# A change to a kernel

A Trainium2 kernel in raw Bass for eight cores. Each change is traced through the code before it is run; then its result is given, and at the end why.

## The inputs

From the reference program:

~~~python
D_MODEL = 1024
BATCH = 1
SEQ = 512
DEPTH = 1
N_META = 16
BLOCK_Q = 128
EPS = 1e-6
ROPE_THETA = 10000.0
ATT_HEADS = 8
Q_LORA = 256
KV_LORA = 128
QK_NOPE = 64
QK_ROPE = 32
V_HEAD = 64
D_ATT = ATT_HEADS * V_HEAD
D_CONV = D_MODEL - D_ATT
CONV_WIDTH = 3
D_MIX = D_ATT + D_CONV
IN_COLS = Q_LORA + KV_LORA + QK_ROPE + 3 * D_CONV
PEER_HEADS = 8
N_KEYS = 128
N_EXPERTS = N_KEYS * N_KEYS
D_KEY = 256
PEER_TOPK = 16
PEER_BLOCK = 64
kernel_name = 'hymba_mla_shortconv_peer_layer'
_drawn_inputs = setup_inputs
def setup_inputs(seed: int = 0) -> dict:
    key = jax.random.key(seed)
    ks = jax.random.split(key, 24)
    f32 = jnp.float32
    def nrm(k, shape, scale):
        return jax.random.normal(k, shape, f32) * scale
    def gain(k, shape):
        return 1.0 + 0.02 * jax.random.normal(k, shape, f32)
    return {
        'x': nrm(ks[0], (BATCH, SEQ, D_MODEL), 1.0),
        'meta_tokens': nrm(ks[1], (N_META, D_MODEL), 1.0),
        'norm1_g': gain(ks[2], (DEPTH, D_MODEL)),
        'w_in': nrm(ks[3], (DEPTH, D_MODEL, IN_COLS), D_MODEL ** -0.5),
        'q_norm_g': gain(ks[4], (DEPTH, Q_LORA)),
        'w_uq': nrm(ks[5], (DEPTH, Q_LORA, ATT_HEADS * (QK_NOPE + QK_ROPE)), Q_LORA ** -0.5),
        'kv_norm_g': gain(ks[6], (DEPTH, KV_LORA)),
        'w_ukv': nrm(ks[7], (DEPTH, KV_LORA, ATT_HEADS * (QK_NOPE + V_HEAD)), KV_LORA ** -0.5),
        'conv_w': nrm(ks[8], (DEPTH, CONV_WIDTH, D_CONV), CONV_WIDTH ** -0.5),
        'conv_b': nrm(ks[9], (DEPTH, D_CONV), 0.01),
        'attn_out_g': gain(ks[10], (DEPTH, D_ATT)),
        'conv_out_g': gain(ks[11], (DEPTH, D_CONV)),
        'w_out': nrm(ks[12], (DEPTH, D_MIX, D_MODEL), D_MIX ** -0.5),
        'norm2_g': gain(ks[13], (DEPTH, D_MODEL)),
        'peer_w_query': nrm(ks[14], (DEPTH, D_MODEL, PEER_HEADS * D_KEY), D_MODEL ** -0.5),
        'peer_keys1': nrm(ks[15], (DEPTH, N_KEYS, D_KEY // 2), (D_KEY // 2) ** -0.5),
        'peer_keys2': nrm(ks[16], (DEPTH, N_KEYS, D_KEY // 2), (D_KEY // 2) ** -0.5),
        'peer_u': nrm(ks[17], (DEPTH, N_EXPERTS, D_MODEL), D_MODEL ** -0.5),
        'peer_v': nrm(ks[18], (DEPTH, N_EXPERTS, D_MODEL), PEER_HEADS ** -0.5),
        'final_g': gain(ks[19], (D_MODEL,)),
    }
def setup_inputs(seed=0):
    import zlib
    import numpy as np
    out = dict(_drawn_inputs(seed))
    spreads = {}
    factors = {'q_norm_g': 3.458,
     'conv_b': 4.998,
     'attn_out_g': 9.913,
     'conv_out_g': 10.423,
     'norm2_g': 9.596,
     'final_g': 8.05}
    for name, (base, spread) in spreads.items():
        noise = np.random.default_rng([zlib.crc32(name.encode()), seed]).standard_normal(out[name].shape)
        drawn = base * np.exp(spread * noise) if base else spread * noise
        out[name] = __import__('jax').numpy.asarray(drawn.astype(out[name].dtype))
    for name, factor in factors.items():
        out[name] = (out[name] * factor).astype(out[name].dtype)
    return out
~~~

## The kernel

This version passes the check below. Parts that the changes do not touch are left out, as marked.

~~~python
from contextlib import ExitStack
import concourse.bass as bass
import numpy as np
from concourse import mybir
CORES = 8
D = 1024
T = 512
META = 16
L = T + META
TOK = T // CORES
HALO = 2
OWN = TOK + HALO
QUAD = 32
KD = D // 128
EPS = 1e-6
HEADS, NOPE, ROPE, VDIM = 8, 64, 32, 64
QL, KVL = 256, 128
DC = 512
CONV_W = 3
NK = 128
TOPK = 16
PAIRS = HEADS // 2
SCALE = float(NOPE + ROPE) ** -0.5
NEG = -3.0e38
MASKED = -1.0e30
KTILES = 5
MT = 64
XPAD = T + 64
HALF_D = D // 2
PART_D = HALF_D // 2
WARM_UP = 4
FIRST = QL + KVL + ROPE
CONV_PARTS = 4
WIDE = 4
NCAND = WIDE * TOPK + (TOPK - WIDE) * 4
VAR_X, VAR_OWN, VAR_HALO, VAR_C, VAR_Q = 0, KTILES, KTILES + 1, KTILES + 2, 2 * KTILES + 2
NVAR = VAR_Q + 1
PART = 8
PARTS = TOPK // PART
ROWS = PAIRS * TOPK
SLOTS = 14
TAIL = 4
WSLOTS = 6
V_G1, V_GQ, V_GKV, V_GA, V_GC, V_G2 = 0, 8, 10, 11, 15, 19
V_CW, V_CB, V_ID = 27, 39, 43
NGAINS = V_ID
V_PAIR, V_IOTA, V_ONE = V_ID + 128, V_ID + 256, V_ID + 384
NSMALL = V_ONE + 1
GROUPS = [(a, a + PART) for a in range(0, ROWS - PART, PART)]
GROUPS += [(ROWS - PART, ROWS - TAIL), (ROWS - TAIL, ROWS)]
def row_at(n):
    return n // TOPK, n % TOPK
def group_at(n):
    first, last = GROUPS[n]
    return first // TOPK, slice(first % TOPK, (last - 1) % TOPK + 1)
def landed(n):
    return 16 * (n // SLOTS + 1)
def build_program(nc):
    f32, f32r, u32 = mybir.dt.float32, mybir.dt.float32r, mybir.dt.uint32
    ALU, ACT, AX = mybir.AluOpType, mybir.ActivationFunctionType, mybir.AxisListType
    def dram(name, shape):
        return nc.dram_tensor(name, shape, f32, kind="ExternalInput").ap()
# ... lines 63 to 72 left out
    y_d = nc.dram_tensor("y", (128, HALF_D), f32, kind="ExternalOutput").ap()
    ctx = ExitStack()
    with ctx:
        def sb(stack, name, shape, dt=f32):
            return stack.enter_context(nc.sbuf_tensor(name, shape, dt))
        small = sb(ctx, "small_t", [128, NSMALL])
        limit = sb(ctx, "limit_t", [128, 2, KTILES])
        ident, pair_sum = small[:, V_ID:V_ID + 128], small[:, V_PAIR:V_PAIR + 128]
# ... lines 81 to 86 left out
        keys = sb(ctx, "keys_t", [128, 2, NK])
        h1 = sb(ctx, "h1", [128, HALF_D])
        hT = sb(ctx, "hT", [128, KD, TOK])
        junk = sb(ctx, "junk", [128, KTILES * 128])
        ss2 = sb(ctx, "ss2", [128, 3])
        table = sb(ctx, "table", [128, 1])
        q_sb = sb(ctx, "q_sb", [128, 2, 128])
        qT = sb(ctx, "qT", [128, 2, 128])
# ... lines 95 to 117 left out
        wq = [sb(ctx, "wq0", [128, KD, DC])]
# ... lines 119 to 169 left out
        Q = [ctx.enter_context(nc.psum_tensor(f"Q{i}", [128, 1024], f32)) for i in range(4)]
        def bank(i, half):
            return Q[i][:, 512 * half:512 * half + 512]
        def across(i):
            return Q[i][:, :].rearrange("p (h n) -> p h n", h=2)[:, :, 0:L // 2]
        meta = slice(MT, MT + META)
        def lat_bank(i):
            return bank(0, 1) if i % 2 else bank(3, 0)
        hT_bank, key_bank = (bank(3, 0), bank(0, 1)), (bank(3, 1), bank(1, 1))
        def halves(columns):
            return columns.rearrange("p (h n) -> p h n", h=2)
        def sem(name):
            return ctx.enter_context(nc.semaphore(name))
        gains_loaded, small_loaded, own_loaded, keys_gain_loaded = (
            sem("gains_loaded"), sem("small_loaded"), sem("own_loaded"), sem("keys_gain_loaded"))
# ... lines 185 to 213 left out
        h1_ready, h1_turned, hT_ready, ss2_ready, ss2_paired, root2_ready, inv2_ready = (
            sem("h1_ready"), sem("h1_turned"), sem("hT_ready"), sem("ss2_ready"), sem("ss2_paired"), sem("root2_ready"), sem("inv2_ready"))
        x2_done = sem("x2_done")
        query_done, query_ready, query_turned, queryT_ready, keys_scored, scores_read = (
            sem("query_done"), sem("query_ready"), sem("query_turned"), sem("queryT_ready"), sem("keys_scored"), sem("scores_read"))
# ... lines 219 to 227 left out
        def _(sp):
# ... lines 229 to 235 left out
            def load_conv(n, h):
                ks = slice(KD // CONV_PARTS * h, KD // CONV_PARTS * (h + 1))
                sp.dma_start(w_conv[n][:, ks, :], wconv_d[n][:, ks, :]).then_inc(wconv_loaded[n][h], 16)
            load_conv(0, 0)
            load_conv(1, 0)
# ... lines 241 to 255 left out
            sp.dma_start(own[:, :], own_d).then_inc(own_loaded, 16)
            sp.dma_start(keys[:, :, :], keys_d).then_inc(keys_gain_loaded, 16)
            sp.dma_start(gain_halves[:, :], gain_d).then_inc(keys_gain_loaded, 16)
            sp.dma_start(wq[0][:, :, :], wq_d[0]).then_inc(wq_loaded[0], 16)
            sp.wait_ge(gates_done, 2)
            for n in range(1, PAIRS):
                sp.dma_start(wq[n][:, :, :], wq_d[n]).then_inc(wq_loaded[n], 16)
            sp.wait_ge(y_ready, 2)
            sp.dma_start(y_d, y_sb[:, :]).then_inc(y_stored, 16)
            sp.wait_ge(y_stored, 16)
        @block.tensor
        def _(pe):
            def parts_of(ap):
                return ap.rearrange("p a b r -> p (a b r)").bitcast(f32)
            def mm(out, lhsT, rhs, start, stop):
                return nc.tensor.matmul(out, lhsT, rhs, start=start, stop=stop)
# ... lines 272 to 299 left out
            last.then_inc(stats_done, 1)
            def conv_cu(ks):
                for k in ks:
                    for n in range(2):
                        pe.wait_ge(wconv_loaded[n][k // (KD // CONV_PARTS)], 16)
                        last = mm(bank(3, 0)[TOK * n:TOK * (n + 1), :], x[:, k, HALO:OWN], w_conv[n][:, k, :], k == 0, k == KD - 1)
                if k == KD - 1:
                    last.then_inc(gates_done, 1)
            def conv_b(ks):
                for k in ks:
                    pe.wait_ge(wconv_loaded[2][k // (KD // CONV_PARTS)], 16)
                    for a in (0, QUAD):
                        mm(bank(3, 1)[a:a + QUAD, :], x[:, k, HALO + a:HALO + a + QUAD], w_conv[2][:, k, :], k == 0, k == KD - 1)
                    for n in range(2):
                        a = TOK + QUAD * n
                        last = mm(bank(3, 1)[a:a + QUAD, :], x[:, k, 0:QUAD], w_conv[n][:, k, :], k == 0, k == KD - 1)
                if k == KD - 1:
                    last.then_inc(gates_done, 1)
            def turn_gates(n):
                pe.wait_ge(gates_taken, n + 1)
                for j in range(4):
                    last = nc.tensor.transpose(bank(3, n)[:, 128 * j:128 * (j + 1)], gates[:, n, 128 * j:128 * (j + 1)], ident)
                last.then_inc(gates_turned, 1)
# ... lines 323 to 328 left out
            for t in range(4):
                last = nc.tensor.transpose(bank(1, 0)[:, 128 * t:128 * (t + 1)], c_nat[:, t, :], ident)
            last.then_inc(c_turned, 1)
            pe.wait_ge(wuq_loaded, 16)
# ... lines 333 to 339 left out
            for t in range(4):
                nc.tensor.transpose(bank(0, 0)[:, 128 * t:128 * (t + 1)], parts_of(k_parts[:, t]), ident)
            nc.tensor.transpose(bank(0, 1)[:, 0:META], c_nat[meta, 4, :], ident[meta, meta])
            nc.tensor.transpose(bank(0, 1)[:, META:2 * META], parts_of(k_parts[meta, 4]), ident[meta, meta]).then_inc(k_turned, 1)
            conv_cu(range(2, 3))
            pe.wait_ge(q_copied, 1)
            for j in range(4):
                last = nc.tensor.transpose(bank(3, 1)[:, TOK * j:TOK * (j + 1)], q_nope[:, 128 * j:128 * (j + 1)], ident[0:TOK, 0:TOK])
            last.then_inc(q_turned, 1)
            conv_cu(range(3, 4))
            pe.wait_ge(wuk_limit_loaded, 32)
            pe.wait_ge(q_nopeT_ready, 1)
            for i in range(PAIRS):
                last = mm(bank(2, 0)[:, 128 * i:128 * (i + 1)], w_uk[:, i, :], q_nopeT[:, i].rearrange("p a t -> p (a t)"), True, True)
            last.then_inc(q_lat_done, 1)
            conv_cu(range(4, 5))
            pe.wait_ge(q_rotated, 1)
            for h in range(HEADS):
                last = nc.tensor.transpose(bank(2, 1)[:, TOK * h:TOK * (h + 1)], parts_of(q_parts[TOK:, h]), ident[TOK:, TOK:])
            last.then_inc(qr_turned, 1)
            def scores(i):
# ... lines 361 to 363 left out
                if i >= 2:
                    pe.wait_ge(max_ready, i - 1)
                cols = slice(128 * i, 128 * (i + 1))
                parts = [slice(n * L // 2, (n + 1) * L // 2) for n in range(2)]
                for n in range(2):
                    mm(bank(i % 2, n)[:, 0:L // 2], q_lat[:, cols], cT[:, parts[n]], True, False)
                if i == 0:
                    pe.wait_ge(q_ropeT_ready, 1)
                for n in range(2):
                    last = mm(bank(i % 2, n)[:, 0:L // 2], q_ropeT[:, cols], k_ropeT[:, parts[n]], False, True)
                last.then_inc(scores_done, 1)
            def turn_probs(i):
                pe.wait_ge(probs_ready, i + 1)
                if i:
                    pe.wait_ge(pT_ready, i)
                else:
                    pe.wait_ge(q_lat_ready, 1)
                for t in range(4):
                    nc.tensor.transpose(bank(2, 0)[:, 128 * t:128 * (t + 1)], probs[:, i % 2, 128 * t:128 * (t + 1)], ident)
                mm(bank(2, 1)[meta, 0:128], probs[:, i % 2, T:L], ident, True, True).then_inc(turned, 1)
            scores(0)
            scores(1)
# ... lines 386 to 396 left out
            for i in range(PAIRS // 2):
                pe.wait_ge(pT_ready, 2 * i + 2)
                if i == 0:
                    pe.wait_ge(z_ready, 1)
                else:
                    pe.wait_ge(max_ready, 3)
                cols = slice(256 * i, 256 * (i + 1))
                for t in range(4):
                    mm(lat_bank(i)[:, 0:256], c_nat[:, t, :], pT[:, t, cols], t == 0, False)
                mm(lat_bank(i)[:, 0:256], c_nat[meta, 4, :], pT_meta[meta, cols], False, True).then_inc(lat_done, 1)
                if i == 0:
                    turn_gates(1)
            def mix_squares(n, to):
                pe.wait_ge(mix_squared, n + 1)
                for a in (0, TOK):
                    last = mm(to[a:a + TOK, 0:1], mixed_sum[:, n, :], ones, True, True)
                last.then_inc(mix_stat, 1)
            def out_conv(js):
                pe.wait_ge(wout_loaded[1], 16)
                pe.wait_ge(mix_ready, 1)
                for j in js:
                    for half in range(2):
                        last = mm(bank(1, 0)[64 * half:64 * half + 64, :], mixed_g[:, 0, j, :], w_out[1][:, j, HALF_D * half:HALF_D * (half + 1)],
                                  j == 0, j == 3)
                if j == 3:
                    last.then_inc(mix_done, 1)
            pe.wait_ge(max_ready, 4)
            out_conv(range(0, 2))
            pe.wait_ge(wuv_loaded, 16)
            pe.wait_ge(lat_ready, PAIRS // 2)
            for h in range(HEADS):
                a = 64 * (h % 2)
                last = mm(bank(0, 0)[a:a + 64, TOK * (h // 2):TOK * (h // 2 + 1)], w_uv[:, VDIM * h:VDIM * (h + 1)],
                          o_lat[:, TOK * h:TOK * (h + 1)], True, True)
            last.then_inc(att_done, 1)
            mix_squares(0, bank(1, 1))
            out_conv(range(2, 4))
            def out_attention(part, js):
                pe.wait_ge(wout_loaded[0], 16)
                pe.wait_ge(mix_ready, 2)
                for j in js:
                    for half in range(2):
                        at = HALF_D * half + PART_D * part
                        last = mm(bank(2, part)[64 * half:64 * half + 64, 0:PART_D], mixed_g[:, 1, j, :], w_out[0][:, j, at:at + PART_D], j == 0, j == 3)
                if j == 3:
                    last.then_inc(mix_done, 1)
            def turn_stream(part):
                pe.wait_ge(h1_ready, part + 1)
                for j in range(2):
                    at = PART_D * part + 128 * j
                    last = nc.tensor.transpose(hT_bank[part][:, 128 * j:128 * (j + 1)], h1[:, at:at + 128], ident)
                last.then_inc(h1_turned, 1)
            out_attention(0, range(0, 2))
            mix_squares(1, bank(3, 1))
            out_attention(0, range(2, 4))
            out_attention(1, range(0, 3))
            turn_stream(0)
            out_attention(1, range(3, 4))
            turned_ks = [a + 2 * part + j for part in range(2) for j in range(2) for a in (0, 4)]
            def query(p, side, ks):
                pe.wait_ge(wq_loaded[p], 16)
                if p:
                    pe.wait_ge(query_ready, 2 * (p - 1) + side + 1)
                for n in ks:
                    k = turned_ks[n]
                    if p == 0:
                        pe.wait_ge(hT_ready, n // 4 + 1)
                    for hh in range(2):
                        at = 256 * hh + 128 * side
                        last = mm(bank(2, side)[64 * hh:64 * hh + 64, 0:128], hT[:, k, :], wq[p][:, k, at:at + 128], n == 0, n == KD - 1)
                if n == KD - 1:
                    last.then_inc(query_done, 1)
            def turn_query(p, side):
                pe.wait_ge(query_ready, 2 * p + side + 1)
                if p == 1:
                    pe.wait_ge(final_ready, 1)
                nc.tensor.transpose(bank(3, 0)[:, 128 * side:128 * (side + 1)], q_sb[:, side, :], ident).then_inc(query_turned, 1)
            def score_keys(p, side):
                pe.wait_ge(queryT_ready, 2 * p + side + 1)
                if p:
                    pe.wait_ge(scores_read, p)
                mm(key_bank[side][:, 0:128], qT[:, side, :], keys[:, side, :], True, True).then_inc(keys_scored, 1)
            def search(p):
                query(p, 0, range(0, KD // 2))
                if p == 0:
                    turn_stream(1)
                    query(p, 1, range(0, KD // 4))
                    pe.wait_ge(ss2_ready, 1)
                    mm(bank(3, 1)[:, 0:1], pair_sum, ss2[:, 0:1], True, True).then_inc(ss2_paired, 1)
                query(p, 0, range(KD // 2, KD))
                query(p, 1, range(KD // 4 if p == 0 else 0, KD // 2))
                pe.wait_ge(keys_gain_loaded, 32)
                turn_query(p, 0)
                query(p, 1, range(KD // 2, 3 * KD // 4))
                score_keys(p, 0)
                query(p, 1, range(3 * KD // 4, KD))
                turn_query(p, 1)
                score_keys(p, 1)
            search(0)
            for k in range(KD):
                for a in (0, TOK):
                    last = mm(Q[0][a:a + TOK, 128 * k:128 * (k + 1)], hT[:, k, :], ident, True, True)
            last.then_inc(x2_done, 1)
            for half in range(2):
                a = 64 * half
                mm(bank(1, 0)[a:a + 64, :], ident[a:a + 64, a:a + 64], h1[a:a + 64, :], True, False)
            pe.wait_ge(keys_gain_loaded, 32)
            mm(bank(3, 0), gain_halves[:, HALF_D:], gain_halves[:, 0:HALF_D], True, True).then_inc(final_spread, 1)
            def keep_warm(cols):
                mm(bank(2, 1)[:, 0:cols], ident, final_gain[:, 0:cols], True, True)
            def add_rows(n):
                for i in range(*GROUPS[n]):
                    pe.wait_ge(diag_ready, i + 1)
                    if i < ROWS - TAIL:
                        pe.wait_ge(row_loaded[i % SLOTS], landed(i))
                    else:
                        pe.wait_ge(tail_loaded[i - ROWS + TAIL], 16)
                    for half in range(2):
                        a = 64 * half
                        at = D + HALF_D * half
                        last = mm(bank(1, 0)[a:a + 64, :], w_diag[:, i % WSLOTS, :], ring[:, i % SLOTS, at:at + HALF_D], False, i == ROWS - 1)
                    last.then_inc(v_added, 1)
            search(1)
            for n in range(len(GROUPS)):
                add_rows(n)
                if n < 2:
                    search(n + 2)
                if n == len(GROUPS) - 2:
                    for _ in range(2):
                        keep_warm(HALF_D)
            pe.wait_ge(out_squared, 1)
            mm(bank(2, 0)[:, 0:1], pair_sum, ss2[:, 1:2], True, True).then_inc(out_paired, 1)
        @block.scalar
        def _(sc):
            def act(to, src, f, **kw):
                return nc.scalar.activation(to, src, f, **kw)
            def bring_table(f):
                act(table[:, :], eps[:, :], f)
# ... lines 535 to 545 left out
            for t in range(KTILES - 1):
                at = (KVL + ROPE) * (t % 3)
                act(junk[:, 128 * t:128 * t + KVL], bank(0, t // 3)[:, at:at + KVL], ACT.Square, accum_out=sums[:, t:t + 1])
            act(junk[MT:, T:T + KVL], bank(2, 1)[MT:, 0:KVL], ACT.Square, accum_out=sums[MT:, KTILES - 1:KTILES]).then_inc(kv_squared, 1)
            sc.wait_ge(var_ready, 1)
            act(root[:, :], var[:, :], ACT.Sqrt).then_inc(root_ready, 1)
            sc.wait_ge(inv_ready, 1)
            act(cqn[:, :], bank(1, 0)[0:TOK, 0:QL], ACT.Copy, scale=inv[0:TOK, VAR_Q:VAR_Q + 1]).then_inc(cqn_ready, 1)
            bring_table(ACT.Exp)
            sc.wait_ge(gains_loaded, 16)
            sc.wait_ge(cq_turned, 1)
            for j in range(2):
                last = act(cqT[:, j, :], bank(3, 1)[:, TOK * j:TOK * (j + 1)], ACT.Copy, scale=small[:, V_GQ + j:V_GQ + j + 1])
            last.then_inc(cqT_ready, 1)
            sc.wait_ge(c_turned, 1)
            act(cT[:, 0:T], bank(1, 0), ACT.Copy).then_inc(cT_ready, 1)
            sc.wait_ge(q_done, 1)
            act(q_nope[:, :], bank(2, 0)[0:TOK, :], ACT.Copy).then_inc(q_copied, 1)
            sc.wait_ge(q_turned, 1)
            for a in range(2):
                rows = slice(NOPE * a, NOPE * (a + 1))
                last = act(q_nopeT[rows, :, a, :], bank(3, 1)[rows, 0:PAIRS * TOK].rearrange("p (i t) -> p i t", t=TOK), ACT.Copy)
            last.then_inc(q_nopeT_ready, 1)
            sc.wait_ge(q_rope_ready, 1)
            act(q_parts[TOK:, :, 0], q_rot[TOK:, 2].unsqueeze(2).broadcast_to([TOK, HEADS, 2, ROPE]), ACT.Copy).then_inc(q_high_ready, 1)
            def take_gates(n):
                sc.wait_ge(gates_done, n + 1)
                act(gates[:, n, :], bank(3, n), ACT.Copy, scale=inv[:, VAR_OWN + n:VAR_OWN + n + 1]).then_inc(gates_taken, 1)
            sc.wait_ge(q_lat_done, 1)
            act(q_lat[:, :], bank(2, 0), ACT.Copy, scale=small[:, V_GKV:V_GKV + 1]).then_inc(q_lat_ready, 1)
            def exponentiate(i):
                sc.wait_ge(max_ready, i + 1)
                if i >= 2:
                    sc.wait_ge(turned, i - 1)
                act(probs[:, i % 2], shifted[:, i % 2], ACT.Exp, bias=row_neg[:, i:i + 1], scale=SCALE,
                    accum_out=row_sum[:, i:i + 1]).then_inc(exp_ready, 1)
            def copy_turned(i):
                sc.wait_ge(turned, i + 1)
                act(pT[:, :, 128 * i:128 * (i + 1)], bank(2, 0).rearrange("p (j q) -> p j q", j=4), ACT.Copy)
                act(pT_meta[meta, 128 * i:128 * (i + 1)], bank(2, 1)[meta, 0:128], ACT.Copy).then_inc(pT_ready, 1)
            exponentiate(0)
            exponentiate(1)
            take_gates(0)
            copy_turned(0)
            exponentiate(2)
            copy_turned(1)
            exponentiate(3)
            bring_table(ACT.Sqrt)
            copy_turned(2)
            take_gates(1)
            copy_turned(3)
            for i in range(PAIRS // 2):
                sc.wait_ge(lat_done, i + 1)
                act(o_lat[:, 256 * i:256 * (i + 1)], lat_bank(i)[:, 0:256], ACT.Copy, scale=small[:, V_GKV:V_GKV + 1]).then_inc(lat_ready, 1)
            for n in range(2):
                if n:
                    sc.wait_ge(mix_ready, 2)
                    act(mixed_sq[:, 1], bank(0, 0)[:, 0:4 * TOK].rearrange("p (j t) -> p j t", j=4), ACT.Square).then_inc(att_squared, 1)
                sc.wait_ge(mix_var, n + 1)
                act(stat_m[:, n, 1:2], stat_m[:, n, 0:1], ACT.Sqrt).then_inc(mix_root, 1)
            sc.wait_ge(h1_ready, 2)
            act(junk[:, 0:HALF_D], h1[:, :], ACT.Square, accum_out=ss2[:, 0:1]).then_inc(ss2_ready, 1)
            sc.wait_ge(ss2_paired, 1)
            sc.wait_ge(constants_set, 1)
            act(ss2[:, 2:3], bank(3, 1)[:, 0:1], ACT.Sqrt, bias=eps[:, :], scale=1.0 / D).then_inc(root2_ready, 1)
            def take_query(p):
                for side in range(2):
                    n = 2 * p + side
                    sc.wait_ge(query_done, n + 1)
                    if n == 0:
                        sc.wait_ge(inv2_ready, 1)
                    if p:
                        sc.wait_ge(query_turned, n - 1)
                    act(q_sb[:, side, :], bank(2, side)[:, 0:128], ACT.Copy, scale=ss2[:, 2:3]).then_inc(query_ready, 1)
                    sc.wait_ge(query_turned, n + 1)
                    if p:
                        sc.wait_ge(keys_scored, n - 1)
                    act(qT[:, side, :], bank(3, 0)[:, 128 * side:128 * (side + 1)], ACT.Copy).then_inc(queryT_ready, 1)
            def gate_of(p):
                sc.wait_ge(chosen, PARTS * (p + 1))
                act(gate[:, p, :], best[:, p, :], ACT.Exp, bias=neg_best[:, p:p + 1], accum_out=gate_sum[:, p:p + 1]).then_inc(gate_exp, 1)
            def gelu_of(n):
                p, part = group_at(n)
                sc.wait_ge(part_dotted, n + 1)
                act(acts[:, p, part], dots[:, p, part], ACT.Gelu_apprx_tanh, scale=ss2[:, 2:3]).then_inc(gelu_ready, 1)
            def diag_of(n):
                sc.wait_ge(weight_ready, n + 1)
                for i in range(*GROUPS[n]):
                    p, j = row_at(i)
                    if i >= WSLOTS:
                        sc.wait_ge(v_added, i - WSLOTS + 1)
                    act(w_diag[:, i % WSLOTS, :], stacked_ident, ACT.Copy, scale=weight[:, p, j:j + 1]).then_inc(diag_ready, 1)
            take_query(0)
            sc.wait_ge(final_spread, 1)
            act(final_gain[:, :], bank(3, 0), ACT.Copy).then_inc(final_ready, 1)
            gate_of(0)
            take_query(1)
            for n in range(len(GROUPS)):
                gelu_of(n)
                diag_of(n)
                if n < 2:
                    take_query(n + 2)
                if n < 3:
                    gate_of(n + 1)
            bring_table(ACT.Sqrt)
            sc.wait_ge(v_added, ROWS)
            act(junk[:, 0:HALF_D], bank(1, 0), ACT.Square, accum_out=ss2[:, 1:2]).then_inc(out_squared, 1)
            sc.wait_ge(out_paired, 1)
            act(ss2[:, 0:1], bank(2, 0)[:, 0:1], ACT.Sqrt, bias=eps[:, :], scale=1.0 / D).then_inc(out_root, 1)
            sc.wait_ge(out_inv, 1)
            act(y_sb[:, PART_D:], y_gained[:, PART_D:], ACT.Copy, scale=ss2[:, 2:3]).then_inc(y_ready, 1)
        @block.gpsimd
        def _(pool):
            for n in range(ROWS - TAIL):
                p, j = row_at(n)
                if n == 0:
                    pool.wait_ge(top_chosen, 1)
                elif n == 1 or j % PART == 0:
                    pool.wait_ge(chosen, n // PART + 1)
                if n >= SLOTS:
                    pool.wait_ge(v_added, n - SLOTS + 1)
                nc.gpsimd.indirect_dma_start(ring[:, n % SLOTS, :], None, experts_d,
                                             bass.IndirectOffsetOnAxis(ap=expert[:, p, j:j + 1], axis=0)).then_inc(row_loaded[n % SLOTS], 16)
            halves_d = experts_d.rearrange("e (h d) -> (e h) d", h=2)
            pool.wait_ge(halves_ready, 1)
            for h in range(2):
                for i in range(TAIL):
                    n = ROWS - TAIL + i
                    if h == 0:
                        pool.wait_ge(v_added, n - SLOTS + 1)
                    nc.gpsimd.indirect_dma_start(ring[:, n % SLOTS, D * h:D * (h + 1)], None, halves_d,
                                                 bass.IndirectOffsetOnAxis(ap=half_row[:, h, i:i + 1], axis=0)).then_inc(
                                                     tail_loaded[i] if h else row_loaded[n % SLOTS], 16)
        @block.vector
        def _(dve):
            steps = [0]
            V = nc.vector
            def chain(ins):
                steps[0] += 1
                ins.then_inc(dve_step, 1)
                dve.wait_ge(dve_step, steps[0])
            def vec(at, j=0):
                return small[:, at + j:at + j + 1]
            V.memset(eps[:, :], EPS).then_inc(constants_set, 1)
            V.memset(junk[:, 0:512], 0.0).then_inc(constants_set, 1)
# ... lines 691 to 697 left out
            for k in range(KD):
                dve.wait_ge(sq_ready, k + 1)
                V.tensor_scalar(x[:, k, 0:L], x[:, k, 0:L], vec(V_G1, k), None, ALU.mult).then_inc(x_ready, 1)
                if k:
                    if k >= 2:
                        dve.wait_ge(sq_added, k - 1)
                    last = V.tensor_tensor(total[:, 0:L], sq[:, 0] if k == 1 else total[:, 0:L], sq[:, k % 2], ALU.add)
                    last.then_inc(sq_added if k < KD - 1 else total_ready, 1)
            dve.wait_ge(stats_done, 1)
            chain(V.tensor_scalar(var[:, 0:VAR_C], bank(1, 1)[:, 0:VAR_C], 1.0 / D, EPS, ALU.mult, ALU.add))
            chain(V.tensor_scalar(eps_var[:, :], var[:, 0:KTILES + 1], EPS, None, ALU.mult))
            dve.wait_ge(cq_squared, 1)
            dve.wait_ge(kv_squared, 1)
# ... lines 711 to 716 left out
            HR = ROPE // 2
            raw_keys = [(slice(0, 128), 0, 3, bank(0, 0)), (slice(0, 128), 3, 4, bank(0, 1)), (slice(MT, 128), 4, 5, bank(2, 1))]
            for p, a, b, src in raw_keys:
                src = src[p, 0:(KVL + ROPE) * (b - a)].rearrange("p (t f) -> p t f", f=KVL + ROPE)[:, :, 0:KVL]
# ... lines 721 to 740 left out
            def block_keys(tiles):
                for t in tiles:
                    n = 128 if t < KTILES - 1 else META
                    chain(V.tensor_scalar(mask[:, 128 * t:128 * t + n], iota[:, 0:n], limit[:, 0, t:t + 1], MASKED, ALU.is_gt, ALU.mult))
                    last = V.scalar_tensor_tensor(mask[:, 128 * t:128 * t + n], iota[:, 0:n], limit[:, 1, t:t + 1], mask[:, 128 * t:128 * t + n],
                                                  ALU.is_lt, ALU.mult)
                chain(last)
# ... lines 748 to 760 left out
            def maximum(i):
                dve.wait_ge(scores_done, i + 1)
                if i >= 2:
                    dve.wait_ge(exp_ready, i - 1)
                chain(V.tensor_tensor_reduce(out=halves(shifted[:, i % 2]), in0=across(i % 2), in1=halves(mask[:, :]), scale=1.0, scalar=NEG,
                                             op0=ALU.add, op1=ALU.max, accum_out=row_max[:, i:i + 1]))
                V.tensor_scalar(row_neg[:, i:i + 1], row_max[:, i:i + 1], -SCALE, None, ALU.mult).then_inc(max_ready, 1)
            def normalise(i):
                dve.wait_ge(exp_ready, i + 1)
                chain(V.reciprocal(row_inv[:, i:i + 1], row_sum[:, i:i + 1]))
                V.tensor_scalar(probs[:, i % 2], probs[:, i % 2], row_inv[:, i:i + 1], None, ALU.mult).then_inc(probs_ready, 1)
            maximum(0)
            maximum(1)
# ... lines 774 to 795 left out
            chain(V.tensor_tensor(zT[:, :, 0:HALO], z_c[:, :, 0:HALO], bcu[:, :, TOK + QUAD:TOK + QUAD + HALO], ALU.mult))
            def over_halo(at):
                return small[:, at:at + 4].unsqueeze(2).broadcast_to([128, 4, HALO])
            for n in range(CONV_W):
                last = V.tensor_tensor(first_taps[:, n], zT[:, :, n:n + HALO], over_halo(V_CW + 4 * n), ALU.mult)
# ... lines 801 to 805 left out
            def add_squares(n):
                V.tensor_reduce(mixed_sum[:, n, :], mixed_sq[:, n].rearrange("p j t -> p t j"), AX.X, ALU.add).then_inc(mix_squared, 1)
            def with_gain(n, src, gain):
                V.tensor_tensor(mixed_g[:, n], src, small[:, gain:gain + 4].unsqueeze(2).broadcast_to([128, 4, TOK]), ALU.mult).then_inc(mix_ready, 1)
# ... lines 810 to 813 left out
            def mix(n, stat_bank):
                dve.wait_ge(mix_stat, n + 1)
                V.tensor_scalar(stat_m[:, n, 0:1], stat_bank[:, 0:1], 1.0 / DC, EPS, ALU.mult, ALU.add).then_inc(mix_var, 1)
                dve.wait_ge(mix_root, n + 1)
                chain(V.reciprocal(stat_m[:, n, 2:3], stat_m[:, n, 1:2]))
# ... lines 819 to 827 left out
            for part in range(2):
                dve.wait_ge(mix_done, part + 2)
                at = slice(PART_D * part, PART_D * (part + 1))
                V.scalar_tensor_tensor(h1[:, at], bank(2, part)[:, 0:PART_D], stat_m[:, 1, 2:3], h1[:, at], ALU.mult, ALU.add).then_inc(h1_ready, 1)
                dve.wait_ge(h1_turned, part + 1)
                js = slice(2 * part, 2 * part + 2)
                hT_k = hT[:, :, :].rearrange("p (a j) t -> p j a t", a=2)[:, js]
                g2_k = small[:, V_G2:V_G2 + KD].rearrange("p (a j) -> p j a", a=2)[:, js].unsqueeze(3).broadcast_to([128, 2, 2, TOK])
                V.tensor_tensor(hT_k, hT_bank[part][:, 0:PART_D].rearrange("p (j a t) -> p j a t", j=2, a=2), g2_k, ALU.mult).then_inc(hT_ready, 1)
            dve.wait_ge(root2_ready, 1)
            steps[0] += 1
            V.reciprocal(ss2[:, 2:3], ss2[:, 2:3]).then_inc(inv2_ready, 1)
            steps[0] -= 1
            def next8(values, vals, idx):
                chain(V.max(vals, values))
                return V.max_index(idx, vals, values)
            def look_up(p, part, n, rank, known=0):
                ranks = iota[:, 0:n].unsqueeze(1).unsqueeze(1).broadcast_to([128, PART, 2, n])
                chain(V.tensor_tensor(hit[:, :, :, 0:n], rank.unsqueeze(3).broadcast_to([128, PART, 2, n]), ranks, ALU.is_equal))
                chain(V.tensor_tensor(hit[:, :, :, 0:n], hit[:, :, :, 0:n], topi_f[:, :, 0:n].unsqueeze(1).broadcast_to([128, PART, 2, n]), ALU.mult))
                with nc.allow_low_precision(reason="whole numbers below NK * NK, of which all but two terms are zero"):
                    V.tensor_reduce(expert[:, p, part.start + known:part.stop], hit[:, known:, :, 0:n], AX.XY, ALU.add).then_inc(chosen, 1)
            def pair_up(to, a, b):
                shape = [128, a.shape[1], b.shape[1]]
                return V.tensor_tensor(to, a.unsqueeze(2).broadcast_to(shape), b.unsqueeze(1).broadcast_to(shape), ALU.add)
            def choose(p):
                first, others = slice(0, PART), slice(PART, TOPK)
                for side in range(2):
                    dve.wait_ge(keys_scored, 2 * p + side + 1)
                    last = next8(key_bank[side][:, 0:128], topv[:, side, first], topi[:, side, first])
                pair_up(cand[:, 0:PART * PART].rearrange("p (a b) -> p a b", a=PART), topv[:, 0, first], topv[:, 1, first])
                V.tensor_scalar(topi_f[:, 0, first], topi[:, 0, first], float(NK), None, ALU.mult)
                chain(last)
                if p == 0:
                    with nc.allow_low_precision(reason="whole numbers below NK * NK"):
                        V.scalar_tensor_tensor(expert[:, p, 0:1], topi[:, 0, 0:1], float(NK), topi[:, 1, 0:1], ALU.mult, ALU.add).then_inc(top_chosen, 1)
                chain(V.tensor_copy(topi_f[:, 1, first], topi[:, 1, first]))
                chain(next8(cand[:, 0:PART * PART], best[:, p, first], flat[:, :]))
                V.tensor_scalar(digit[:, 0], flat[:, :], 3, None, ALU.logical_shift_right)
                chain(V.tensor_scalar(digit[:, 1], flat[:, :], 7, None, ALU.bitwise_and))
                look_up(p, first, PART, digit[:, 0:2].rearrange("p s k -> p k s"), 1 if p == 0 else 0)
                V.tensor_scalar(neg_best[:, p:p + 1], best[:, p, 0:1], -1.0, None, ALU.mult)
                for side in range(2):
                    last = V.match_replace(rest[:, side, :], topv[:, side, first], key_bank[side][:, 0:128], NEG)
                chain(last)
                dve.sem_inc(scores_read, 1)
                for side in range(2):
                    last = next8(rest[:, side, :], topv[:, side, others], topi[:, side, others])
                pair_up(cand[:, 0:WIDE * TOPK].rearrange("p (a b) -> p a b", a=WIDE), topv[:, 0, 0:WIDE], topv[:, 1])
                chain(last)
                V.tensor_scalar(topi_f[:, 0, others], topi[:, 0, others], float(NK), None, ALU.mult)
                V.tensor_copy(topi_f[:, 1, others], topi[:, 1, others])
                chain(pair_up(cand[:, WIDE * TOPK:].rearrange("p (a b) -> p a b", b=4), topv[:, 0, WIDE:], topv[:, 1, 0:4]))
                chain(V.match_replace(cand2[:, :], best[:, p, first], cand[:, :], NEG))
                chain(next8(cand2[:, :], best[:, p, others], flat[:, :]))
                V.tensor_scalar(digit[:, 0], flat[:, :], 2, None, ALU.logical_shift_right)
                V.tensor_scalar(digit[:, 1], flat[:, :], 4, None, ALU.logical_shift_right)
                V.tensor_scalar(digit[:, 2], flat[:, :], 12, None, ALU.bitwise_and)
                V.tensor_scalar(digit[:, 3], flat[:, :], 3, None, ALU.bitwise_and)
                chain(V.tensor_scalar(digit[:, 4], flat[:, :], TOPK * WIDE, None, ALU.bitwise_and))
                V.scalar_tensor_tensor(pos[:, :, 0], digit[:, 0], -12.0, digit[:, 1], ALU.add, ALU.max)
                chain(V.scalar_tensor_tensor(pos[:, :, 1], digit[:, 4], 0.0, digit[:, 2], ALU.is_equal, ALU.mult))
                chain(V.tensor_tensor(pos[:, :, 1], pos[:, :, 1], digit[:, 3], ALU.add))
                look_up(p, others, TOPK, pos[:, :, :])
            def invert_gate(p):
                dve.wait_ge(gate_exp, p + 1)
                chain(V.reciprocal(gate_inv[:, p:p + 1], gate_sum[:, p:p + 1]))
            def dot_rows(n):
                first, last = GROUPS[n]
                for i in range(first, last):
                    p, j = row_at(i)
                    dve.wait_ge(row_loaded[i % SLOTS], landed(i))
                    V.tensor_tensor_reduce(out=ring[:, i % SLOTS, 0:D], in0=ring[:, i % SLOTS, 0:D], in1=Q[0][:, :], scale=1.0, scalar=0.0,
                                           op0=ALU.mult, op1=ALU.add, accum_out=dots[:, p, j:j + 1]).then_inc(u_dotted, 1)
                dve.wait_ge(u_dotted, last)
                dve.sem_inc(part_dotted, 1)
            def weigh(n):
                p, part = group_at(n)
                dve.wait_ge(gelu_ready, n + 1)
                V.scalar_tensor_tensor(weight[:, p, part], acts[:, p, part], gate_inv[:, p:p + 1], gate[:, p, part],
                                       ALU.mult, ALU.mult).then_inc(weight_ready, 1)
            choose(0)
            dve.wait_ge(x2_done, 1)
            for n in range(len(GROUPS)):
                dot_rows(n)
                if n in (0, 2, 4, 6):
                    invert_gate(n // 2)
                weigh(n)
                if n < 3:
                    choose(n + 1)
                if n == 2:
                    dve.wait_ge(chosen, PARTS * PAIRS)
                    chain(V.tensor_scalar(half_row[:, 0, :], expert[:, PAIRS - 1, TOPK - TAIL:], 1, None, ALU.logical_shift_left))
                    V.tensor_scalar(half_row[:, 1, :], half_row[:, 0, :], 1, None, ALU.bitwise_or).then_inc(halves_ready, 1)
            dve.wait_ge(out_squared, 1)
            V.tensor_tensor(y_gained[:, :], bank(1, 0), final_gain[:, :], ALU.mult)
            dve.wait_ge(out_root, 1)
            V.reciprocal(ss2[:, 2:3], ss2[:, 0:1]).then_inc(out_inv, 1)
            dve.wait_ge(out_inv, 1)
            V.tensor_scalar(y_sb[:, 0:PART_D], y_gained[:, 0:PART_D], ss2[:, 2:3], None, ALU.mult).then_inc(y_ready, 1)
def _rope_table(position):
    inv = (1.0 / (np.float32(10000.0) ** (np.arange(0, ROPE, 2, dtype=np.float32) / np.float32(ROPE)))).astype(np.float32)
    angle = position.astype(np.float32)[..., None] * inv
    cos, sin = np.cos(angle), np.sin(angle)
    return np.stack([np.concatenate([cos, cos], -1), np.concatenate([-sin, sin], -1)], -2).astype(np.float32)
def _lay_out(x, meta_tokens, norm1_g, w_in, q_norm_g, w_uq, kv_norm_g, w_ukv, conv_w, conv_b, attn_out_g, conv_out_g,
             w_out, norm2_g, peer_w_query, peer_keys1, peer_keys2, peer_u, peer_v, final_g):
    c = np.ascontiguousarray
    def columns(g):
        return g.reshape(-1, 128).T
    def by_k(w):
        return c(w.reshape(-1, 128, w.shape[-1]).transpose(1, 0, 2))
    def split(rows):
        return c(rows.reshape(-1, 2, HALF_D).transpose(1, 0, 2).reshape(-1, HALF_D))
    wi = w_in[0]
    o3 = QL + KVL + ROPE
    bcu = [wi[:, o3 + n * DC:o3 + (n + 1) * DC] for n in range(3)]
    q = w_uq[0].reshape(QL, HEADS, NOPE + ROPE)
    kv = w_ukv[0].reshape(KVL, HEADS, NOPE + VDIM)
    p = np.arange(128)
    constants = [np.eye(128), (p[:, None] % TOK == p[None, :] % TOK), np.tile(p, (128, 1)), np.ones((128, 1))]
    small = np.concatenate([columns(norm1_g[0]), columns(q_norm_g[0]), columns(kv_norm_g[0]), columns(attn_out_g[0]), columns(conv_out_g[0]),
                            columns(norm2_g[0]), columns(conv_w[0].reshape(-1)), columns(conv_b[0])]
                           + [a.astype(np.float32) for a in constants], 1)
    seq = np.concatenate([meta_tokens, x[0]], 0)
    shared = {
        "small": c(small),
        "final_gain": c(np.concatenate([final_g.reshape(2, HALF_D), (p[None, :] // TOK == np.arange(2)[:, None]).astype(np.float32)], 1)),
        "w_first": by_k(wi[:, :o3]),
        "w_uq": by_k(np.concatenate([q[:, :, :NOPE].reshape(QL, -1), q[:, :, NOPE:].reshape(QL, -1)], 1)),
# ... lines 958 to 961 left out
        "w_query": np.stack([by_k(peer_w_query[0][:, DC * n:DC * (n + 1)]) for n in range(PAIRS)]),
        "keys": c(np.stack([peer_keys1[0].T, peer_keys2[0].T], 1)),
        "experts": c(np.concatenate([peer_u[0], peer_v[0]], 1)),
    }
    maps = []
    for core in range(CORES):
        at = META + TOK * core
        order = (at - HALO + np.arange(L)) % L
        key_pos = np.concatenate([order[:T], np.zeros(MT, int), order[T:], np.zeros(128 - MT - META, int)])
        places = np.stack([HALO + p % TOK, np.full(128, L - (at - HALO))], 1)
        maps.append(shared | {
            "x_cols": c(seq[order].T.reshape(KD, 128, L).transpose(1, 0, 2)),
            "own_split": split(seq[at:at + TOK]),
            "limit": (places[:, :, None] - 128 * np.arange(KTILES)).astype(np.float32),
            "rope_k": c(_rope_table(key_pos).reshape(KTILES, 128, 2, ROPE).transpose(1, 0, 2, 3)),
            "rope_q": _rope_table(at + np.arange(TOK)),
        })
    return maps
def kernel(**inputs):
    import concourse.bacc as bacc
    from concourse.bass_utils import run_bass_kernel_spmd
    maps = _lay_out(**{n: np.asarray(a) for n, a in inputs.items()})
    nc = bacc.Bacc("TRN2", target_bir_lowering=False, num_devices=1)
    build_program(nc)
    result = run_bass_kernel_spmd(nc, maps, core_ids=list(range(CORES)))
    y = np.stack([r["y"] for r in result.results])
    return np.ascontiguousarray(y.reshape(CORES, 2, TOK, HALF_D).transpose(0, 2, 1, 3).reshape(1, T, D))
~~~

## The check

Each version is built for the chip and then run in the instruction-level simulator with its race detector on. The run must end, and the outputs must be finite and agree with the reference within bounds. A version can fail by a data race, a semaphore race, a deadlock, NaN or inf, wrong values, a read of memory that it has not written, or a refusal by the build. The simulator fills memory that was never written with NaN and refuses most reads of bytes that still belong to an earlier tile. The race detector takes semaphore waits and drains, with what follows from them, as order. Queue order serves between TensorE's matmuls and transposes, except in the row-tile case below; on another engine it does not order a compute instruction's write after an earlier compute instruction's read, whatever the distance. It also counts as data races, when nothing orders them, two engines on one PSUM bank and 32-partition quadrant, reads included; two matmuls from different row tiles of one tiling mode into one bank and quadrant; and two Pool instructions in which different Q7 cores both read or both write the same 16 partitions, the cores being counted from each operand's start partition. A wait on an engine's compute instruction covers its earlier compute instructions. Most reads of SBUF or PSUM bytes last written under another tensor's name are refused, padding included.

## Change 1, to the kernel above

~~~diff
--- before.py
+++ after.py
@@ -453,45 +453,43 @@
             turn_stream(0)
             out_attention(1, range(3, 4))
             turned_ks = [a + 2 * part + j for part in range(2) for j in range(2) for a in (0, 4)]
-            def query(p, side, ks):
+            def query(p, ns):
                 pe.wait_ge(wq_loaded[p], 16)
                 if p:
-                    pe.wait_ge(query_ready, 2 * (p - 1) + side + 1)
-                for n in ks:
+                    pe.wait_ge(query_ready, p)
+                for n in ns:
                     k = turned_ks[n]
                     if p == 0:
                         pe.wait_ge(hT_ready, n // 4 + 1)
                     for hh in range(2):
-                        at = 256 * hh + 128 * side
-                        last = mm(bank(2, side)[64 * hh:64 * hh + 64, 0:128], hT[:, k, :], wq[p][:, k, at:at + 128], n == 0, n == KD - 1)
+                        last = mm(bank(2, 0)[64 * hh:64 * hh + 64, 0:256], hT[:, k, :], wq[p][:, k, 256 * hh:256 * (hh + 1)], n == 0, n == KD - 1)
                 if n == KD - 1:
                     last.then_inc(query_done, 1)
-            def turn_query(p, side):
-                pe.wait_ge(query_ready, 2 * p + side + 1)
+            def turn_query(p):
+                pe.wait_ge(query_ready, p + 1)
                 if p == 1:
                     pe.wait_ge(final_ready, 1)
-                nc.tensor.transpose(bank(3, 0)[:, 128 * side:128 * (side + 1)], q_sb[:, side, :], ident).then_inc(query_turned, 1)
-            def score_keys(p, side):
-                pe.wait_ge(queryT_ready, 2 * p + side + 1)
+                for side in range(2):
+                    last = nc.tensor.transpose(bank(3, 0)[:, 128 * side:128 * (side + 1)], q_sb[:, side, :], ident)
+                last.then_inc(query_turned, 1)
+            def score_keys(p):
+                pe.wait_ge(keys_gain_loaded, 32)
+                pe.wait_ge(queryT_ready, p + 1)
                 if p:
                     pe.wait_ge(scores_read, p)
-                mm(key_bank[side][:, 0:128], qT[:, side, :], keys[:, side, :], True, True).then_inc(keys_scored, 1)
+                for side in range(2):
+                    mm(key_bank[side][:, 0:128], qT[:, side, :], keys[:, side, :], True, True).then_inc(keys_scored, 1)
             def search(p):
-                query(p, 0, range(0, KD // 2))
+                query(p, range(0, KD // 4))
                 if p == 0:
                     turn_stream(1)
-                    query(p, 1, range(0, KD // 4))
+                query(p, range(KD // 4, KD // 2))
+                if p == 0:
                     pe.wait_ge(ss2_ready, 1)
                     mm(bank(3, 1)[:, 0:1], pair_sum, ss2[:, 0:1], True, True).then_inc(ss2_paired, 1)
-                query(p, 0, range(KD // 2, KD))
-                query(p, 1, range(KD // 4 if p == 0 else 0, KD // 2))
-                pe.wait_ge(keys_gain_loaded, 32)
-                turn_query(p, 0)
-                query(p, 1, range(KD // 2, 3 * KD // 4))
-                score_keys(p, 0)
-                query(p, 1, range(3 * KD // 4, KD))
-                turn_query(p, 1)
-                score_keys(p, 1)
+                query(p, range(KD // 2, KD))
+                turn_query(p)
+                score_keys(p)
             search(0)
             for k in range(KD):
                 for a in (0, TOK):
@@ -609,18 +607,12 @@
             sc.wait_ge(constants_set, 1)
             act(ss2[:, 2:3], bank(3, 1)[:, 0:1], ACT.Sqrt, bias=eps[:, :], scale=1.0 / D).then_inc(root2_ready, 1)
             def take_query(p):
-                for side in range(2):
-                    n = 2 * p + side
-                    sc.wait_ge(query_done, n + 1)
-                    if n == 0:
-                        sc.wait_ge(inv2_ready, 1)
-                    if p:
-                        sc.wait_ge(query_turned, n - 1)
-                    act(q_sb[:, side, :], bank(2, side)[:, 0:128], ACT.Copy, scale=ss2[:, 2:3]).then_inc(query_ready, 1)
-                    sc.wait_ge(query_turned, n + 1)
-                    if p:
-                        sc.wait_ge(keys_scored, n - 1)
-                    act(qT[:, side, :], bank(3, 0)[:, 128 * side:128 * (side + 1)], ACT.Copy).then_inc(queryT_ready, 1)
+                sc.wait_ge(query_done, p + 1)
+                sc.wait_ge(query_turned, p)
+                act(q_sb[:, :, :], halves(bank(2, 0)[:, 0:256]), ACT.Copy, scale=ss2[:, 2:3]).then_inc(query_ready, 1)
+                sc.wait_ge(query_turned, p + 1)
+                sc.wait_ge(keys_scored, 2 * p)
+                act(qT[:, :, :], halves(bank(3, 0)[:, 0:256]), ACT.Copy).then_inc(queryT_ready, 1)
             def gate_of(p):
                 sc.wait_ge(chosen, PARTS * (p + 1))
                 act(gate[:, p, :], best[:, p, :], ACT.Exp, bias=neg_best[:, p:p + 1], accum_out=gate_sum[:, p:p + 1]).then_inc(gate_exp, 1)
@@ -635,7 +627,6 @@
                     if i >= WSLOTS:
                         sc.wait_ge(v_added, i - WSLOTS + 1)
                     act(w_diag[:, i % WSLOTS, :], stacked_ident, ACT.Copy, scale=weight[:, p, j:j + 1]).then_inc(diag_ready, 1)
-            take_query(0)
             sc.wait_ge(final_spread, 1)
             act(final_gain[:, :], bank(3, 0), ACT.Copy).then_inc(final_ready, 1)
             gate_of(0)
@@ -906,6 +897,11 @@
                 dve.wait_ge(gelu_ready, n + 1)
                 V.scalar_tensor_tensor(weight[:, p, part], acts[:, p, part], gate_inv[:, p:p + 1], gate[:, p, part],
                                        ALU.mult, ALU.mult).then_inc(weight_ready, 1)
+            dve.wait_ge(query_done, 1)
+            dve.wait_ge(inv2_ready, 1)
+            V.tensor_scalar(q_sb[:, :, :], halves(bank(2, 0)[:, 0:256]), ss2[:, 2:3], None, ALU.mult).then_inc(query_ready, 1)
+            dve.wait_ge(query_turned, 1)
+            V.tensor_copy(qT[:, :, :], halves(bank(3, 0)[:, 0:256])).then_inc(queryT_ready, 1)
             choose(0)
             dve.wait_ge(x2_done, 1)
             for n in range(len(GROUPS)):
~~~

### Trace

1. The hunks in order.
 - PE `query`: drops `side`. It writes `bank(2, 0)` columns 0:256 instead of 128 columns in each of `bank(2, 0)` and `bank(2, 1)`, and waits `query_ready` at p.
 - PE `turn_query` and `score_keys`: both sides per call, with `query_turned` and `queryT_ready` counted once per p. `keys_gain_loaded` moves into `score_keys`.
 - PE `search`: new order.
 - ScalarE `take_query`: one copy of [128, 2, 128] each for `q_sb` and `qT`. The call for p = 0 is removed.
 - VectorE: the two copies for p = 0 are added before `choose(0)`.

2. Shapes and legality. `wq[p][:, k, 256 * hh:256 * (hh + 1)]` is hh = 0: 0:256 and hh = 1: 256:512. The old columns `256 * hh + 128 * side` for sides 0 and 1 were the same set, side-major. Output columns 0:128 are therefore side 0 and 128:256 side 1. `halves(bank(2, 0)[:, 0:256])` gives [128, 2, 128], which matches `q_sb` and `qT`. A 256-column fp32 output takes 1024 bytes of a 2048-byte bank. `tensor_scalar` has one PSUM tensor and an SBUF pointer scalar `ss2[:, 2:3]`, and `tensor_copy` has one PSUM input. VectorE may take one tensor from PSUM, so both are legal.

3. Accumulation. Could the two `n == 0` starts clear each other? hh = 0 writes partitions 0 to 63 and hh = 1 writes 64 to 127. The Trainium skill's PSUM page gives the cleared zone as the bank times the quadrants written, so the groups are disjoint. Only one group is open per quadrant, and the interleaved writes go to `bank(0, 1)` (`turn_stream(1)`) and `bank(3, 1)` (`ss2_paired`). K is 128 in each matmul, so there is no split into row tiles.

4. `search(0)` by hand. `query(0, 0..1)` waits `hT_ready` 1. That VectorE instruction comes after the `h1` part 0 read of `bank(2, 0)`, so overwriting it is ordered. `turn_stream(1)` waits `h1_ready` 2. n = 2, 3 still need only `hT_ready` 1. Then `ss2_ready` comes from ScalarE, which needs `h1_ready` 2 and nothing later from PE. n = 4..7 need `hT_ready` 2, which VectorE gives after `h1_turned` 2. At n = 7 `query_done` becomes 1.

5. Does VectorE now block something it needs? Its order is `hT_ready` 2, `root2_ready`, reciprocal with `inv2_ready`, then `query_done` 1. `root2_ready` needs `ss2_paired`, issued before n = 4. `inv2_ready` is raised by the preceding reciprocal, and the new wait makes its result visible to the pointer scalar. The copy raises `query_ready` to 1, PE transposes twice, `query_turned` becomes 1, VectorE copies `qT`, and `queryT_ready` becomes 1. `score_keys(0)` raises `keys_scored` to 2, and `choose(0)` waits 1 and 2. No cycle appears.

6. `turn_query` increments only on the second transpose. Is the first finished? The skill's TensorE page says MATMULs start and complete in program order, and a transpose is one, so `query_turned` covers both. The second transpose clears written-bits, not data; columns 0:128 stay readable.

7. `bank(3, 0)` conflicts. At p = 0 VectorE reads it and `queryT_ready` 1 follows. PE waits for that in `score_keys(0)` before the `final_spread` matmul overwrites the bank. ScalarE's next read of it comes only after `final_spread`, so the two engines' reads are apart. `turn_query(1)` waits `final_ready`. For p = 2, `score_keys(1)` already waited `queryT_ready` 2, so the earlier read is complete.

8. `bank(2, 0)` for p = 1: `query` waits `query_ready` 1, raised by the VectorE copy. For p = 2 and 3 it waits 2 and 3, raised by ScalarE. `keep_warm` writes `bank(2, 1)`, which no query uses now. Its last printed reader is the VectorE `h1` part 1 read, which `h1_ready` 2 covers.

9. Semaphores with two incrementing engines: can ScalarE meet a wait meant for VectorE? ScalarE's first `query_ready` increment follows `query_done` 2, which PE reaches only after `query_ready` 1. Its first `queryT_ready` increment follows `query_turned` 2, which PE issues after `queryT_ready` 1. Both pairs are ordered. `query_done` and `query_turned` come from PE alone.

10. Removed waits. `take_query(0)` carried ScalarE's `inv2_ready` wait, and ScalarE still reads `ss2[:, 2:3]` in `take_query(1)`. There `query_done` 2 follows `query_ready` 1, whose producer came after VectorE's own `inv2_ready` wait. The value is thus ordered, and the Gelu reads come later still.

11. Rewrites by ScalarE at p = 1. `q_sb` waits `query_turned` 1, after both PE reads of VectorE's data. `qT` waits `keys_scored` 2, after both matmuls. At p = 3 the values are 3 and 6, which match 3 calls and 6 scores. `score_keys(p)` waits `scores_read` p for both banks, and `choose` raises it after both `match_replace` reads.

12. Other overwrites. `score_keys(0)` writes `bank(3, 1)`, which ScalarE read for the square root; `root2_ready`, VectorE and `query_ready` 1 order that. VectorE's last `ss2[:, 2:3]` write follows its own early read through `query_ready` 1, `query_turned` 1 and its wait on that. `keys` is read only after `keys_gain_loaded` 32.

13. Later loop. ScalarE runs the final-gain copy, `gate_of(0)` (`chosen` 2), then `take_query(1)`. PE in `search(1)` needs `query_ready` 2, `queryT_ready` 2 and `scores_read` 1, all reachable. `add_rows(0)` then waits on `diag_ready`, after `gelu_of(0)`. `take_query(2)` follows `diag_of(0)` as `search(2)` follows `add_rows(0)`, and p = 3 runs alike.

14. Weighing: no fault was reached. The riskiest new access is VectorE's read of `bank(3, 0)` for `qT` before the final-gain matmul reuses that bank; `pe.wait_ge(queryT_ready, p + 1)` closes it. The forecast is a pass.

Verdict before the run: it passes the check (chance of passing: 92 in 100).

### Result

The version passed the check.

## Why change 1 passed

A near version failed with a data race:

~~~text
PsumBankConflict: PSUM bank conflict (core 0): DVE READ(Q2) and the earlier Activation READ(Q2) both use PSUM bank 4, partitions 0-31, and nothing orders them: the earlier instruction is Activation instruction #49 and engine DVE is only synchronized with Activation instructions through #48.
Prior Instruction I-940 : ACT Activation wait:S[inv2_ready]>=1 out=[dt.float32@q_sb_set:[[256, 128], [1, 128]]] in=[dt.float32@Q2_set:[[1024, 128], [1, 128]], 0, dt.float32@ss2_set+2:[[3, 128], [1, 1]], 0] func=ActivationFunctionType.Copy  update:S[query_ready]++1
[cut]
~~~

From that version to this one (the hunks that bear on the fault; 3 others are left out):

~~~diff
--- before.py
+++ after.py
@@ -608,17 +608,10 @@
             act(ss2[:, 2:3], bank(3, 1)[:, 0:1], ACT.Sqrt, bias=eps[:, :], scale=1.0 / D).then_inc(root2_ready, 1)
             def take_query(p):
-                sides = slice(0, 1) if p == 0 else slice(0, 2)
-                columns = slice(0, 128 * sides.stop)
                 sc.wait_ge(query_done, p + 1)
-                if p == 0:
-                    sc.wait_ge(inv2_ready, 1)
-                else:
-                    sc.wait_ge(query_turned, p)
-                act(q_sb[:, sides, :], bank(2, 0)[:, columns].rearrange("p (s n) -> p s n", n=128), ACT.Copy,
-                    scale=ss2[:, 2:3]).then_inc(query_ready, sides.stop)
+                sc.wait_ge(query_turned, p)
+                act(q_sb[:, :, :], halves(bank(2, 0)[:, 0:256]), ACT.Copy, scale=ss2[:, 2:3]).then_inc(query_ready, 1)
                 sc.wait_ge(query_turned, p + 1)
-                if p:
-                    sc.wait_ge(keys_scored, 2 * p)
-                act(qT[:, sides, :], bank(3, 0)[:, columns].rearrange("p (s n) -> p s n", n=128), ACT.Copy).then_inc(queryT_ready, sides.stop)
+                sc.wait_ge(keys_scored, 2 * p)
+                act(qT[:, :, :], halves(bank(3, 0)[:, 0:256]), ACT.Copy).then_inc(queryT_ready, 1)
             def gate_of(p):
                 sc.wait_ge(chosen, PARTS * (p + 1))
@@ -635,5 +628,4 @@
                         sc.wait_ge(v_added, i - WSLOTS + 1)
                     act(w_diag[:, i % WSLOTS, :], stacked_ident, ACT.Copy, scale=weight[:, p, j:j + 1]).then_inc(diag_ready, 1)
-            take_query(0)
             sc.wait_ge(final_spread, 1)
             act(final_gain[:, :], bank(3, 0), ACT.Copy).then_inc(final_ready, 1)
@@ -908,7 +900,7 @@
             dve.wait_ge(query_done, 1)
             dve.wait_ge(inv2_ready, 1)
-            V.tensor_scalar(q_sb[:, 1, :], bank(2, 0)[:, 128:256], ss2[:, 2:3], None, ALU.mult).then_inc(query_ready, 1)
+            V.tensor_scalar(q_sb[:, :, :], halves(bank(2, 0)[:, 0:256]), ss2[:, 2:3], None, ALU.mult).then_inc(query_ready, 1)
             dve.wait_ge(query_turned, 1)
-            V.tensor_copy(qT[:, 1, :], bank(3, 0)[:, 128:256]).then_inc(queryT_ready, 1)
+            V.tensor_copy(qT[:, :, :], halves(bank(3, 0)[:, 0:256])).then_inc(queryT_ready, 1)
             choose(0)
             dve.wait_ge(x2_done, 1)
~~~

The place most likely to break was the handover of the p = 0 query in `bank(2, 0)`. Both sides now share one PSUM bank, so two engines may not read it without an order between them. In this version one VectorE instruction reads all 256 columns: `V.tensor_scalar(q_sb[:, :, :], halves(bank(2, 0)[:, 0:256]), ss2[:, 2:3], ...)`. `take_query(0)` is gone, so ScalarE has no p = 0 read of that bank. Its first query read there follows `sc.wait_ge(query_done, p + 1)` at p = 1, and PE reaches that count only after `pe.wait_ge(query_ready, p)`, which the VectorE read raises.

The near version split the copy. ScalarE took columns 0:128, through `sides = slice(0, 1) if p == 0`, and VectorE took `bank(2, 0)[:, 128:256]`. Both waited only `query_done` and `inv2_ready`, so nothing ordered the two reads. The message names exactly this: DVE READ(Q2) against Activation READ(Q2), bank 4, partitions 0-31. The prior instruction I-940 waits `inv2_ready` and writes `q_sb`.

The deciding rule, stated in the check and in the Trainium skill's PSUM page, is that two engines' reads of one bank and quadrant conflict even at disjoint columns. The near version's `bank(3, 0)` copies were split the same way; the printed part of the message does not name them.

On a chip. No chip run of this version is shown, and a pass in the simulator leaves that open.

The trace in hindsight. The forecast was right. Step 9 with step 8 decided it: ScalarE's first `query_done` wait is 2, behind VectorE's `query_ready` 1; step 7 does the same for `bank(3, 0)`. Recounted: `query_ready`, `queryT_ready` and `query_turned` end at 4 and `keys_scored` at 8.

Step 11 holds: at p = 3, `query_turned` 3 counts three `turn_query` calls by PE before the `q_sb` rewrite, and `keys_scored` 6 counts six score matmuls before the `qT` rewrite. 

The result settles the deadlock doubts of steps 5 and 13 for the simulator. The change touches no left-out line.

To carry over. When a PSUM copy is divided between ScalarE and VectorE, or moved from one to the other, check that their reads of each bank and quadrant are ordered by a semaphore chain, even when the columns are disjoint.
